# A change to a kernel

A Trainium2 kernel in raw Bass. Each change is traced through the code before it is run; then its result is given, and at the end why.

## The inputs

From the reference program:

~~~python
D_MODEL = 1024
BATCH = 1
SEQ = 256
DEPTH = 2
RET_HEADS = 4
RET_DK = 128
RET_DV = 256
RET_QK = RET_HEADS * RET_DK
RET_V = RET_HEADS * RET_DV
RET_CHUNK = 128
ROPE_BASE = 10000.0
SB_HEADS = 8
SB_DH = 64
SB_W = SB_HEADS * SB_DH
SB_BLOCK = 128
FF = ((8 * D_MODEL + 3 * 256 - 1) // (3 * 256)) * 256
NORM_EPS = 1e-6
IN_SPLITS = (RET_QK, RET_QK, RET_V, RET_V, SB_W, SB_W, SB_W, D_MODEL, D_MODEL)
IN_COLS = sum(IN_SPLITS)
HEAD_DIM = 64
MLA_HEADS = 8
MLA_Q_RANK = 256
MLA_KV_RANK = 128
MLA_NOPE = 64
MLA_ROPE = 32
MLA_V = 64
DSA_HEADS = 4
IDX_HEADS = 8
IDX_DIM = 32
DSA_TOPK_MAX = 256
DIL_CONFIGS = ((128, 1), (512, 4), (2048, 16))
DIL_HEADS = 4
MIX_WIDTH = (MLA_HEADS + DSA_HEADS + DIL_HEADS) * HEAD_DIM
ROPE_THETA = 500000.0
ROT_HEAD_DIMS = HEAD_DIM // 4
ROT_IDX_DIMS = IDX_DIM // 4
Q_BLOCK = 128
N_GROUPS = 4
EXPERTS_PER_GROUP = 8
TOP_K_IN_GROUP = 2
EXPERT_HIDDEN = 256
DEEPNORM_ALPHA = (2.0 * DEPTH) ** 0.25
DEEPNORM_BETA = (8.0 * DEPTH) ** -0.25
def setup_inputs(seed=0):
    out = dict(first_inputs(seed))
    for name, value in second_inputs(seed + 1).items():
        if name != "x":
            out[name + "_2"] = value
    return out
def setup_inputs(seed=0):
    import zlib
    import numpy as np
    out = dict(_drawn_inputs(seed))
    spreads = {}
    factors = {'mla_q_norm_2': 8.0,
     'mla_kv_norm_2': 7.293,
     'router_group_b_2': 7.055,
     'router_expert_b_2': 6.209}
    for name, (base, spread) in spreads.items():
        noise = np.random.default_rng([zlib.crc32(name.encode()), seed]).standard_normal(out[name].shape)
        drawn = base * np.exp(spread * noise) if base else spread * noise
        out[name] = __import__('jax').numpy.asarray(drawn.astype(out[name].dtype))
    for name, factor in factors.items():
        out[name] = (out[name] * factor).astype(out[name].dtype)
    return out
~~~

## The kernel

This version passes the check below. Parts that the changes do not touch are left out, as marked.

~~~python
from contextlib import ExitStack
import concourse.bass as bass
import numpy as np
from concourse import mybir
F32 = mybir.dt.float32
F32R = mybir.dt.float32r
BF16 = mybir.dt.bfloat16
I32 = mybir.dt.int32
U32 = mybir.dt.uint32
ALU = mybir.AluOpType
ACT = mybir.ActivationFunctionType
AX_X = mybir.AxisListType.X
# ... lines 13 to 29 left out
FF = 2816
PAIRS = FF // (2 * P)
# ... lines 32 to 59 left out
    def __init__(self, seq, after=None):
# ... lines 61 to 69 left out
    def before(self, key, layer, more=0):
# ... lines 71 to 80 left out
def mixer_banks():
# ... lines 82 to 90 left out
    seq += [("rT", kp) for kp in range(4)] + [("ret", i) for i in range(4)] + [("sb", i) for i in range(4)]
    seq += [("mT", kp) for kp in range(4)] + [("wo", i) for i in range(4)]
# ... lines 93 to 95 left out
    out += [(("gu", i), 4 + i % 4) for i in range(2 * PAIRS)]
    return Turns(out)
def mixer_units():
    seq = [(c, half) for c, _ in CHUNKS for half in range(2)]
    seq += [("w_ret_o", u) for u in range(4)] + [("w_sb_o", u) for u in range(2)] + [("w_out", u) for u in range(4)]
    for p in range(PAIRS):
        seq += [("gate", p), ("up", p)] + ([("down", p - 1)] if p > 0 else [])
    seq += [("down", PAIRS - 1)]
    return Turns([(key, n % RING) for n, key in enumerate(seq)])
def attention_banks(after):
# ... lines 106 to 124 left out
    for pass_ in range(2):
        out += [(("xg", pass_, n), GATHER_BANKS[n % len(GATHER_BANKS)]) for n in range(2 * KT)]
        out += [(("pT", pass_, 0), 2), (("pT", pass_, 1), 3), (("slots", pass_), 1)]
        for g in range(GROUPS):
            for e in range(EXPERTS):
                out += [(("gu", pass_, g, e), 4 + e % 2), (("hT", pass_, g, e), 6 + e % 2)]
# ... lines 131 to 181 left out
def build(nc, src, out, debug=None):
# ... lines 183 to 187 left out
    with ctx:
# ... lines 189 to 194 left out
        ps = ctx.enter_context(nc.psum_tensor("ps", [P, BANKS, 512], F32))
# ... lines 196 to 295 left out
        before = carve(P)
# ... lines 297 to 327 left out
        S = mqk[:, 0:6 * TRI].rearrange("p (a n) -> p a n", a=2)
# ... lines 329 to 377 left out
        unit_read = signal("unit_read", len(CHUNKS) + 3 + 1 + 3 + 2 * PAIRS - 1)
# ... lines 379 to 426 left out
        sb_gated = signal("sb_gated", 4)
# ... lines 428 to 430 left out
        g_silu = signal("g_silu", 2 * PAIRS)
        gu_mul = signal("gu_mul", 2 * PAIRS)
        gu_high = signal("gu_high", 2 * PAIRS)
        gu_done = signal("gu_done", 2 * PAIRS)
# ... lines 435 to 513 left out
        def bank_of(key):
            return ps[:, banks[key], :]
# ... lines 516 to 518 left out
        for kp in range(4):
            bank_read["nT", kp] = (nT_dve, 2 * kp + 2)
            bank_read["nT2", kp] = (nT_dve, 8 + 2 * kp + 2)
            bank_read["rT", kp] = (rT_dve, kp + 1)
            bank_read["mT", kp] = (mT_dve, kp + 1)
# ... lines 524 to 540 left out
        for i in range(2 * PAIRS):
            bank_read["gu", i] = (gu_mul, i + 1)
# ... lines 543 to 580 left out
        for p in range(2, PAIRS + 1):
            said += [("down", p - 2)] + ([("gate", p)] if p < PAIRS else [])
# ... lines 583 to 585 left out
        def released(key, l, step=0):
# ... lines 587 to 589 left out
            fill = {"up": ("gu", 2 * u + 1), "down": ("ffn", 3), "w_ret_o": ("ret", 3), "w_sb_o": ("sb", 3),
# ... lines 591 to 595 left out
        def released2(key, l):
# ... lines 597 to 602 left out
            if name in ("gate", "up"):
                fill = ("gu",) + key[1:]
# ... lines 605 to 796 left out
        def _(pe):
            def claim(key, l, more=0):
                old = held_before(banks, key)
                if old is not None:
                    signal_, k = bank_read[old]
                    pe.wait_ge(signal_.sem, signal_.at(l, k) + more)
                return bank_of(key)
# ... lines 804 to 810 left out
            def keep_running(acc, n):
                for _ in range(n):
                    nc.tensor.matmul(acc, ones[:].bitcast(BF16)[:, 0:P],
                                     ones[:].bitcast(BF16).unsqueeze(1).to_broadcast([P, 2, 2 * P]),
                                     start=True, stop=True)
            def project(c, l, piece=None):
                for u in range(2):
                    w = weights((c, u), l)
                    for t in range(TT):
                        acc = claim((c, t), l) if u == 0 else bank_of((c, t))
# ... lines 821 to 829 left out
            def project_turned(c, l):
                for u in range(2):
                    w = weights((c, u), l)
                    for b in range(2):
                        acc = claim((c, b), l) if u == 0 else bank_of((c, b))
# ... lines 835 to 843 left out
            def turn(key, a, b, l):
                acc = claim(key, l)
# ... lines 846 to 858 left out
            def triangle(key, kt_, qt_, l):
                acc = claim(key, l)
                nc.tensor.matmul(acc[:, 0:SEQ], kt_[:, 0:P], qt_, start=True, stop=True)
                nc.tensor.matmul(acc[:, SEQ:TRI], kt_[:, P:SEQ], qt_[:, P:SEQ], start=True,
                                 stop=True).then_inc(filled[banks[key]], 1)
            def suffix_sums(h, l):
                pe.wait_ge(sp_masked.sem, sp_masked.at(l, h + 1))
                acc = claim(("c", h), l)
                nc.tensor.matmul(acc[:, 0:SEQ], suffix[:], sp[:, h, 0:SEQ], start=True, stop=False)
                nc.tensor.matmul(acc[:, P:SEQ], ones[:], sp[:, h, SEQ:TRI], start=False, stop=True)
                nc.tensor.matmul(acc[:, SEQ:TRI], suffix[:], sp[:, h, SEQ:TRI], start=True,
                                 stop=True).then_inc(filled[banks[("c", h)]], 1)
            def stick_out(hp, l):
                pe.wait_ge(w_masked.sem, w_masked.at(l, 2 * hp + 2))
                acc = claim(("so", hp), l)
                for e in range(2):
                    h = 2 * hp + e
                    o = acc[e * DS:(e + 1) * DS, :]
                    nc.tensor.matmul(o[:, 0:SEQ], sv[:, 0, h * DS:(h + 1) * DS], sp[:, h, 0:SEQ],
                                     start=True, stop=False)
                    mm = nc.tensor.matmul(o[:, P:SEQ], sv[:, 1, h * DS:(h + 1) * DS], sp[:, h, SEQ:TRI],
                                          start=False, stop=True)
                mm.then_inc(filled[banks[("so", hp)]], 1)
            def retention_out(h, l):
                pe.wait_ge(st_in.sem, st_in.at(l, h + 1))
                acc = claim(("ro", h), l)
                v = [rv[:, t, h * DV:(h + 1) * DV] for t in range(TT)]
                nc.tensor.matmul(acc[:, 0:DV], ST[:, h, 0:P], v[0], start=True, stop=True)
                nc.tensor.matmul(acc[:, DV:2 * DV], ST[:, h, P:SEQ], v[0], start=True, stop=False)
                nc.tensor.matmul(acc[:, DV:2 * DV], ST[:, h, SEQ:TRI], v[1], start=False,
                                 stop=True).then_inc(filled[banks[("ro", h)]], 1)
            def output_product(name, w_name, aT, n_units, l, ready, per_unit):
                for u in range(n_units):
                    w = weights((w_name, u), l)
                    pe.wait_ge(ready.sem, ready.at(l, per_unit * (u + 1)))
                    for j in range(2):
                        for i in range(4):
                            t, half = divmod(i, 2)
                            if u == 0 and j == 0:
                                claim((name, i), l)
                            last = u == n_units - 1 and j == 1
                            mm = product3(bank_of((name, i)), [a[:, 2 * u + j, t * P:(t + 1) * P] for a in aT],
                                          [a[:, j, half * 512:(half + 1) * 512] for a in w],
                                          start=(u == 0 and j == 0), stop=last)
                            if last:
                                mm.then_inc(filled[banks[(name, i)]], 1)
                    if u < n_units - 1:
                        mm.then_inc(unit_read.sem, 1)
            def gate_up(p, l, step, first=False):
                for name, at in (("gate", 0), ("up", SEQ)):
                    w = weights((name, p), l, step)
                    for j in range(2):
                        key = ("gu", 2 * p + j)
                        acc = claim(key, l, step * 4) if name == "gate" else bank_of(key)
                        for k in range(KT):
                            if first and name == "gate" and j == 0:
                                pe.wait_ge(nT_dve.sem, nT_dve.at(l, 8 + k + 1))
                            mm = product3(acc[:, at:at + SEQ], [a[:, k, j * P:(j + 1) * P] for a in w], X(k),
                                          start=(k == 0), stop=(k == KT - 1))
                        if name == "up":
                            mm.then_inc(filled[banks[key]], 1)
                    if name == "gate":
                        mm.then_inc(unit_read.sem, 1)
            def down(p, l, step, begin=False, end=False):
                w = weights(("down", p), l, step)
                for j in range(2):
                    tile = 2 * p + j
                    pe.wait_ge(gu_done.sem, gu_done.at(l, tile + 1) + step * 4)
                    for i in range(4):
                        t, half = divmod(i, 2)
                        if begin and j == 0:
                            claim(("ffn", i), l)
                        mm = product3(bank_of(("ffn", i)),
                                      [a[:, tile % 4, t * P:(t + 1) * P] for a in (guT, guTlow)],
                                      [a[:, j, half * 512:(half + 1) * 512] for a in w],
                                      start=(begin and j == 0), stop=(end and j == 1))
                        if end and j == 1:
                            mm.then_inc(filled[banks[("ffn", i)]], 1)
                if not end:
                    mm.then_inc(unit_read.sem, 1)
# ... lines 939 to 944 stand in the diff
                project_turned("sq", l)
                project_turned("sk", l)
                project("rv0", l)
                turn_heads("qT", 0, l)
                turn_heads("kT", 1, l)
                project("rv1", l)
                pe.wait_ge(qT_in.sem, qT_in.at(l, 2))
                pe.wait_ge(kT_in.sem, kT_in.at(l, 2))
                for h in range(HR):
                    triangle(("rs", h), kT[:, h, :], qT[:, h, :], l)
                pe.wait_ge(sqk_in.sem, sqk_in.at(l, 4))
                for h in range(HS):
                    rows = slice((h % 2) * DS, (h % 2 + 1) * DS)
                    triangle(("z", h), skT[rows, h // 2, :], sqT[rows, h // 2, :], l)
                project("sv", l)
                project("rg0", l)
                pe.wait_ge(rv_in.sem, rv_in.at(l, 4))
                for h in range(HR):
                    retention_out(h, l)
                project("rg1", l)
                pe.wait_ge(const_in, N_CONST * 16)
                for h in range(HS):
                    suffix_sums(h, l)
                project("gr0", l)
                project("gr1", l)
                pe.wait_ge(sv_in.sem, sv_in.at(l, 2))
                for hp in range(HS // 2):
                    stick_out(hp, l)
                project("gs0", l)
                project("gs1", l)
                pe.wait_ge(ret_gated.sem, ret_gated.at(l, 2))
                for kp in range(4):
                    turn(("rT", kp), lambda t: retn[:, t, 2 * kp * P:(2 * kp + 1) * P],
# ... lines 978 to 988 stand in the diff
                down(0, l, 0, begin=True)
                with pe.Fori(0, (PAIRS - 3) // 2) as it:
                    for p in (1, 2):
                        gate_up(p + 1, l, it)
                        down(p, l, it)
                gate_up(PAIRS - 1, l, 0)
                down(PAIRS - 2, l, 0)
                down(PAIRS - 1, l, 0, end=True)
            def claim2(key, l):
                old = held_before(banks2, key)
                if old is not None and old in read2:
                    signal_, k = read2[old]
                    pe.wait_ge(signal_.sem, signal_.at(l, k))
                return bank2(key)
            def unit(key, l, more=0):
                pe.wait_ge(landed[units2[key]], (units2.before(key, l) + 1 + more) * 16)
                return ring[:, units2[key], :]
            def weights2(key, l):
                n = split2.index(key)
                pe.wait_ge(low2_done.sem, low2_done.at(l, n + 1))
                return [a[:, 0:used(key)].rearrange("p (k n) -> p k n", k=4 if key[0] in COL2 else 2)
                        for a in (high[:, n % HIGH, :], ring[:, units2[key], :])]
            def fill(mm, key):
                mm.then_inc(filled[banks2[key]], 1)
            def project2(c, l, first=False):
                width = COL2[c][1]
                for u in range(2):
                    w = weights2((c, u), l)
                    for t in range(TT):
                        acc = (claim2((c, t), l) if u == 0 else bank2((c, t)))[:, 0:width]
                        for k in range(4):
                            if first and t == 0 and k % 2 == 0:
                                pe.wait_ge(bT_low.sem, bT_low.at(l, 2 * u + k // 2 + 1))
                            mm = product3(acc, X(4 * u + k, slice(t * P, (t + 1) * P)), [a[:, k, :] for a in w],
                                          start=(u == 0 and k == 0), stop=(u == 1 and k == 3))
                        if u == 1:
                            fill(mm, (c, t))
                    if u == 0:
                        mm.then_inc(unit_read2.sem, 1)
            def turn2(key, blocks, l):
                acc = claim2(key, l)
                for j, block_ in enumerate(blocks):
                    for t in range(TT):
                        a = block_(t)
                        mm = nc.tensor.transpose(acc[0:a.shape[1], j * SEQ + t * P:j * SEQ + (t + 1) * P], a, ident[:])
                fill(mm, key)
            def turn_stream(name, l, buf, n, split):
                for kp in range(4):
                    if split:
                        blocks = [lambda t, k=k: buf[:, t, k::8] for k in (2 * kp, 2 * kp + 1)]
                    else:
                        blocks = [lambda t, k=k: buf[:, t, k * P:(k + 1) * P] for k in (2 * kp, 2 * kp + 1)]
                    turn2((name, kp), blocks, l)
                if n == 2:
                    keep_running(bank2(("router", 0)), 4)
                    pe.wait_ge(xT2_act.sem, xT2_act.at(l, 2))
                    pe.wait_ge(xT2_dve.sem, xT2_dve.at(l, 2))
            def index_scores(h, l):
                rows = slice(h % 4 * DI, h % 4 * DI + DI)
                acc = claim2(("rel", h), l)
                nc.tensor.matmul(acc[:, 0:P], qiT[rows, h // 4, 0:P], kkT[rows, 1, 0:P], start=True, stop=True)
                fill(nc.tensor.matmul(acc[:, P:TRI], qiT[rows, h // 4, P:SEQ], kkT[rows, 1, :],
                                      start=True, stop=True), ("rel", h))
            def head_operands(j):
                if j < HM:
                    return [(mqT[0:96, j, :], mkT[0:96, j, :])]
                if j < HM + HX:
                    n = j - HM
                    rows = slice(n % 2 * HD, (n % 2 + 1) * HD)
                    return [(dsT[rows, n // 2, :], kkT[rows, 0, :])]
                out_ = []
                for c in range(len(DILATED)):
                    n = c * HX + j - HM - HX
                    rows = slice(n % 2 * HD, (n % 2 + 1) * HD)
                    out_.append((dqT[rows, n // 2, :], dkT[rows, n // 2, :]))
                return out_
            def head_scores(j, l):
                ops = head_operands(j)
                if len(ops) == 1:
                    q, k = ops[0]
                    acc = claim2(("S", j, 0), l)
                    keep_running(acc, 2)
                    nc.tensor.matmul(acc[:, 0:P], q[:, 0:P], k[:, 0:P], start=True, stop=True)
                    fill(nc.tensor.matmul(acc[:, P:TRI], q[:, P:SEQ], k, start=True, stop=True), ("S", j, 0))
                    return
                for part, which in enumerate(((0, 1), (2,))):
                    acc = claim2(("S", j, part), l)
                    keep_running(acc, 1)
# ... lines 1077 to 1123 left out
            with pe.Fori(0, LAYERS) as l:
# ... lines 1125 to 1201 left out
                keep_running(bank2(("xT2", 3)), 34)
# ... lines 1203 to 1210 left out
                keep_running(bank2(("ranks", 0)), 8)
# ... lines 1212 to 1218 left out
                def moe_pass(pass_):
# ... lines 1220 to 1259 left out
                    def gate_up2(n):
# ... lines 1261 to 1266 left out
                        acc = bank2(("gu", 0, g, e))
# ... lines 1268 to 1277 left out
                        fill_p(mm, "gu", g, e)
# ... lines 1279 to 1309 left out
                    keep_running(bank2(("xg", 0, 1)), 12)
# ... lines 1311 to 1327 left out
                    keep_running(bank2(("yg", 0, 0, 0)), 50)
# ... lines 1329 to 1341 left out
        def _(act):
            def content(key, l, more=0):
                act.wait_ge(filled[banks[key]], banks.before(key, l, more) + 1)
                return bank_of(key)
# ... lines 1346 to 1366 left out
            with act.Fori(0, LAYERS) as l:
# ... lines 1368 to 1430 left out
                for kp in range(4):
                    leave_high(("rT", kp), l, flat(retT[:, 2 * kp:2 * kp + 2, :]), rT_act)
# ... lines 1433 to 1437 left out
                for kp in range(4):
                    leave_high(("mT", kp), l, flat(T8[:, 2 * kp:2 * kp + 2, :]), mT_act)
# ... lines 1440 to 1443 left out
                def gate(p, step):
                    for i in (2 * p, 2 * p + 1):
                        acc = content(("gu", i), l, step)
# ... lines 1447 to 1454 left out
                with act.Fori(0, (PAIRS - 3) // 2) as it:
# ... lines 1456 to 1460 left out
                gate(PAIRS - 1, 0)
# ... lines 1462 to 1475 left out
            with act.Fori(0, LAYERS) as l:
# ... lines 1477 to 1538 left out
                def moe_pass(pass_):
# ... lines 1540 to 1574 left out
                    for n in range(last + 1):
# ... lines 1576 to 1583 left out
                        acc = content_p("gu", *divmod(n, EXPERTS))
# ... lines 1585 to 1604 left out
        def _(dve):
            def content(key, l, more=0):
                dve.wait_ge(filled[banks[key]], banks.before(key, l, more) + 1)
                return bank_of(key)
# ... lines 1609 to 1681 left out
            with dve.Fori(0, LAYERS) as l:
# ... lines 1683 to 1723 left out
                for h in range(HR + 1):
# ... lines 1725 to 1733 left out
                    if h >= 1:
                        g = h - 1
                        dve.wait_ge(head_rstd.sem, head_rstd.at(l, g + 1))
                        acc = bank_of(("ro", g))
# ... lines 1738 to 1765 left out
                for kp in range(4):
                    leave_low(("rT", kp), l, flat(retTlow[:, 2 * kp:2 * kp + 2, :]),
# ... lines 1768 to 1784 left out
                content(("mT", 3), l)
                for kp in range(4):
                    leave_low(("mT", kp), l, flat(T8low[:, 2 * kp:2 * kp + 2, :]),
# ... lines 1788 to 1798 left out
                def gate_times_up(p, step):
                    for i in (2 * p, 2 * p + 1):
# ... lines 1801 to 1803 left out
                        nc.vector.tensor_tensor(gu_full[:, i % 4, :], bank_of(("gu", i))[:, SEQ:2 * SEQ],
# ... lines 1805 to 1810 left out
                with dve.Fori(0, (PAIRS - 3) // 2) as it:
# ... lines 1812 to 1816 left out
                gate_times_up(PAIRS - 1, 0)
# ... lines 1818 to 1841 left out
            with dve.Fori(0, LAYERS) as l:
# ... lines 1843 to 2078 left out
                def moe_pass(pass_):
# ... lines 2080 to 2098 left out
                    for n in range(last + 1):
# ... lines 2100 to 2110 left out
                        acc = content_p("gu", g, e)
# ... lines 2112 to 2144 left out
        def _(pool):
# ... lines 2146 to 2154 left out
            with pool.Fori(0, LAYERS) as l:
# ... lines 2156 to 2190 left out
                with pool.Fori(0, (PAIRS - 3) // 2) as it:
                    for i in range(4, 8):
                        split_product(i, it)
                for i in range(2 * PAIRS - 2, 2 * PAIRS):
# ... lines 2195 to 2250 left out
PASS_KEYS = ("pT", "slots", "xg", "gu", "hT", "yg", "sc")
# ... lines 2252 to 2264 left out
~~~

## The check

Each version is built for the chip and then run in the instruction-level simulator with its race detector on. The run must end, and the outputs must be finite and agree with the reference within bounds. A version can fail by a data race, a semaphore race, a deadlock, NaN or inf, wrong values, a read of memory that it has not written, or a refusal by the build. The simulator fills memory that was never written with NaN and refuses most reads of bytes that still belong to an earlier tile. The race detector takes semaphore waits and drains, with what follows from them, as order. Queue order serves between TensorE's matmuls and transposes, except in the row-tile case below; on another engine it does not order a compute instruction's write after an earlier compute instruction's read, whatever the distance. It also counts as data races, when nothing orders them, two engines on one PSUM bank and 32-partition quadrant, reads included; two matmuls from different row tiles of one tiling mode into one bank and quadrant; and two Pool instructions in which different Q7 cores both read or both write the same 16 partitions, the cores being counted from each operand's start partition. A wait on an engine's compute instruction covers its earlier compute instructions. Most reads of SBUF or PSUM bytes last written under another tensor's name are refused, padding included.

## Change 1, to the kernel above

~~~diff
--- before.py
+++ after.py
@@ -939,6 +939,7 @@
             pe.wait_ge(first_in, N_FIRST * 16)
             pe.wait_ge(const_set, 1)
             with pe.Fori(0, LAYERS) as l:
+                keep_running(bank_of(("gu", 2 * PAIRS - 1)), 24)
                 turn_norm("nT", l, 0)
                 project("rq", l, piece=0)
                 project("rk", l)
@@ -978,11 +979,13 @@
                          lambda t: retn[:, t, (2 * kp + 1) * P:(2 * kp + 2) * P], l)
                 output_product("ret", "w_ret_o", (retT, retTlow), 4, l, rT_dve, 1)
                 output_product("sb", "w_sb_o", (sbT, sbTlow), 2, l, sbT_in, 2)
+                keep_running(claim(("mT", 0), l), 10)
                 pe.wait_ge(merged.sem, merged.at(l, 4))
                 for kp in range(4):
                     turn(("mT", kp), lambda t: xn[:, t, 2 * kp * P:(2 * kp + 1) * P],
                          lambda t: xn[:, t, (2 * kp + 1) * P:(2 * kp + 2) * P], l)
                 output_product("wo", "w_out", (T8, T8low), 4, l, mT_dve, 1)
+                keep_running(bank_of(("mT", 3)), 16)
                 turn_norm("nT2", l, 2)
                 gate_up(0, l, 0, first=True)
                 gate_up(1, l, 0)
~~~

### Trace

1. The hunks in order.
 - Top of the PE layer loop: 24 matmuls from `ones`, written to the bank of `("gu", 2 * PAIRS - 1)`.
 - After `output_product("sb", ...)`: `claim(("mT", 0), l)`, then 10 matmuls into that bank, ahead of `pe.wait_ge(merged.sem, merged.at(l, 4))`.
 - After `output_product("wo", ...)`: 16 matmuls into the bank of `("mT", 3)`, ahead of `turn_norm("nT2", l, 2)`.
 - No semaphore increment, tile or allocation is added.

2. Legality. `keep_running` issues `nc.tensor.matmul(acc, ones[:].bitcast(BF16)[:, 0:P], ...to_broadcast([P, 2, 2 * P]), start=True, stop=True)`. The moving operand has 2 * 256 = 512 columns, and `bank_of` gives `ps[:, banks[key], :]`, which is 512 fp32, or one 2 KiB bank. The output is PSUM, which the Trainium skill's PSUM page names as TensorE's only target. Contraction is over all 128 partitions, so one full row tile is used. Legal.

3. Is `ones` written before the first trip? The added call follows `pe.wait_ge(first_in, N_FIRST * 16)` and `pe.wait_ge(const_set, 1)`. In contrast, `suffix_sums` reads `suffix` and `ones` after `pe.wait_ge(const_in, N_CONST * 16)`. The writer of `ones` is in omitted lines. If it is a memset behind `const_set`, the read is ordered; if it is one of the `const_in` loads, the first trip reads unwritten bytes. The printed lines show no such load, and a PE wait on `const_set` before any matmul fits a set operand. This stays a residual risk.

4. Hunk 1, bank. FF = 2816 gives PAIRS = 2816 / 256 = 11, so the key is `("gu", 21)`. Its bank is 4 + 21 % 4 = 5. Gu tiles 18, 19, 20, 21 use banks 6, 7, 4, 5, so tile 21 is the last gu entry in bank 5, and the gu entries are appended last in `mixer_banks`.

5. Are the previous layer's reads of bank 5 over when l = 1 begins? `bank_of` does not wait. The preceding PE work is `down(PAIRS - 1, l, 0, end=True)`: p = 10, tiles 20 and 21, with `pe.wait_ge(gu_done.sem, gu_done.at(l, tile + 1) + step * 4)`, hence counts 21 and 22. The 22nd product is made from `gu_full[:, i % 4, :]`, which DVE writes while reading `bank_of(("gu", i))[:, SEQ:2 * SEQ]`. ACT's read of the gate half comes before that multiply because the product needs the silu. The split in `split_product` consumes `gu_full`, so `gu_done` 22 should follow both reads. The exact waits inside gate, multiply and split are omitted, but the data chain requires them. In trip l = 0 nothing printed has touched bank 5.

6. What follows hunk 1? The next tenant of bank 5 is also written by PE, behind the filler in its queue. Its PE write overwrites the filler with a starting matmul or transpose. The filler makes no `filled` increment, so `banks.before(key, l) + 1` counts stay as they were. A reader waits on the real producer's increment, which covers PE's earlier matmuls. Closed.

7. Hunk 2. `claim` finds the prior holder by `held_before` and waits on its `bank_read`. `turn(("mT", 0))` later claims again with the same arguments, and `wait_ge` consumes nothing, so the repeat passes. Could it deadlock? The holder's filling matmuls are already issued: `ret` and `sb` products both precede the claim. Their readers need no later PE instruction unless a reader waited on mT itself, which would already block the old order through `merged`. No cycle.

8. Does the claim cover every reader of that bank, now that the filler precedes the `merged` wait? The sequence is rT 4, ret 4, sb 4, mT 4, wo 4. An eight-bank cycle would put ret 0 before mT 0. The `bank_read` entry for ret and the assignment at lines 93 to 95 are omitted. The map is meant to name the last reader, and `claim` waits for the one that it names. If ret 0 had another reader covered only by `merged`, the filler would race with it; nothing printed shows one.

9. Hunk 3. `output_product("wo", ..., 4, l, mT_dve, 1)` waits at u = 0, 1, 2, 3 for `mT_dve` 1, 2, 3, 4. The map has `bank_read["mT", kp] = (mT_dve, kp + 1)`, so mT 3 needs exactly 4, already met at u = 3. ACT's `leave_high` read precedes because the low part subtracts the high part. This closes the reader side.

10. Does the filler destroy live wo sums? The four wo keys follow mT directly; in a ring of eight banks they take the other four. The wo accumulators are live while mT tiles are being turned out, which also favours separate banks. The exact numbers are omitted. The next tenant, nT2 or later, writes in PE queue order and starts afresh, so the filler's values never reach a reader. The `start=True` clear is confined to the filler's own bank.

11. Weighing. The riskiest write is the unclaimed one into bank 5 at l = 1, closed by the `gu_done` wait for tile 21 in the last `down`. The mT 3 filler is closed by `mT_dve` 4 and the mT 0 filler by its claim. The remaining doubts are the origin of `ones` and the omitted bank map. No printed line yields a failure, so the forecast is that the check passes.

Verdict before the run: it passes the check (chance of passing: 82 in 100).

### Result

The version passed the check. It also gave the right result on a Trainium2 chip.

## Why change 1 passed

A near version failed with a data race:

~~~text
PsumBankConflict: PSUM bank conflict (core 0): DVE READ(ps) and the earlier PE WRITE(ps) both use PSUM bank 1, partitions 0-31, and nothing orders them: the earlier instruction is PE instruction #1022 and engine DVE is only synchronized with PE instructions through #1012.
Prior Instruction I-2597 :  PE Matmult out=[dt.float32@ps_set+512:[[4096, 128], [1, 512]]] in=[dt.bfloat16@ones_set:[[256, 128], [0, 2], [1, 256]], dt.bfloat16@ones_set:[[256, 128], [1, 128]]] start_tensor_calc=True stop_tensor_calc=True tile_size=(128, 128) tile_position=(0, 0) 
[cut]
~~~

From that version to this one:

~~~diff
--- before.py
+++ after.py
@@ -980,5 +980,5 @@
                 output_product("ret", "w_ret_o", (retT, retTlow), 4, l, rT_dve, 1)
                 output_product("sb", "w_sb_o", (sbT, sbTlow), 2, l, sbT_in, 2)
-                keep_running(bank_of(("rT", 3)), 10)
+                keep_running(claim(("mT", 0), l), 10)
                 pe.wait_ge(merged.sem, merged.at(l, 4))
                 for kp in range(4):
~~~

The place easiest to break is the ten-matmul filler ahead of `pe.wait_ge(merged.sem, merged.at(l, 4))`. At that point the `ret` and `sb` sums may still be read. `keep_running(claim(("mT", 0), l), 10)` holds it back: `claim` executes `pe.wait_ge(signal_.sem, signal_.at(l, k) + more)` for the bank's previous holder, and `mT` 0 is the next tenant anyway.

The near version used `bank_of(("rT", 3))`, which never waits. Its message reports a PE write by a bf16 `ones` matmul in bank 1 against a DVE read, with DVE synchronized with PE only through #1012 while the write is #1022. The distance is ten, the filler's length, so #1022 is likely its last matmul and #1012 the last `sb` product. If banks rotate by eight here (the assignment is left out), `sb` 3 holds the bank of `rT` 3, eight places later, and `mT` 0 follows `ret` 0.

The rule comes from the check and the PSUM page: two engines on one bank and quadrant need an order. The other fillers are closed by reads already awaited: `gu_done` 22 and `mT_dve` 4. The simulator and the chip both passed the full version.

The trace in hindsight. The forecast was right. Steps 7 and 8 decided it: the claim waits for the previous holder's reader and cannot form a cycle. Recounted: 11 pairs, tile 21 in bank 5, 512 columns, `mT_dve` 4 all hold. Step 3's doubt about `ones` is settled in the simulator, where a plain matmul's read of memory not yet written, or one unordered with its writer, fails the check; step 8's doubt about another reader is settled there too. Steps 3 and 5 to 10 rest partly on left-out lines: the writer of `ones`, the gate and split waits, `held_before`, the high/low evacuation and the bank assignment.

To carry over. When filler matmuls are added to a PSUM bank between phases, find the bank's current tenant, not the key's old one, and check that PE has waited for that tenant's last reader, through a claim or an earlier wait.
